# ScalarE activation-table preloading around the conformer layernorm stage of the trunk

A Trainium2 kernel in raw Bass, reviewed for correctness before it was run.

## The reference

~~~python
import jax, jax.numpy as jnp
from jax import lax
import numpy as np
D_MODEL = 1024
BATCH = 1
SEQ = 256
DEPTH = 1
CHUNK = 64
Q_BLOCK = 128
MEM_LEN = 256
D_MIX = D_MODEL
MLA_HEADS = 8
MLA_NOPE = 64
MLA_ROPE = 32
MLA_V = 64
MLA_WIDTH = MLA_HEADS * MLA_V
Q_LORA = 256
KV_LORA = 128
ROPE_THETA = 10000.0
CONV_CH = D_MIX - MLA_WIDTH
CONV_WIDTH = 31
IN_COLS = Q_LORA + KV_LORA + MLA_ROPE + 2 * CONV_CH
X_HEADS = 4
X_HEAD_DIM = D_MODEL // X_HEADS
N_EXPERTS = 32
TOP_K = 4
D_FF_EXPERT = D_MODEL
SWIGLU_LIMIT = 7.0
SWIGLU_ALPHA = 1.702
MOE_BLOCK = 256
NORM_EPS = 1e-5
MAX_OFFSET = 4096
kernel_name = "hybrid_mla_conformer_memxattn_moe"
def rmsnorm(x, g):
    xf = x.astype(jnp.float32)
    y = xf * lax.rsqrt(jnp.mean(xf * xf, axis=-1, keepdims=True) + NORM_EPS)
    return (y * g.astype(jnp.float32)).astype(x.dtype)
def layernorm(x, g, b):
    xf = x.astype(jnp.float32)
    mu = jnp.mean(xf, axis=-1, keepdims=True)
    var = jnp.mean(jnp.square(xf - mu), axis=-1, keepdims=True)
    y = (xf - mu) * lax.rsqrt(var + NORM_EPS)
    return (y * g.astype(jnp.float32) + b.astype(jnp.float32)).astype(x.dtype)
def rope_angles(pos):
    inv = ROPE_THETA ** (-jnp.arange(0, MLA_ROPE, 2, dtype=jnp.float32) / MLA_ROPE)
    ang = pos.astype(jnp.float32)[..., None] * inv
    return jnp.cos(ang), jnp.sin(ang)
def apply_rope(x, cos, sin):
    half = x.shape[-1] // 2
    x1 = x[..., :half].astype(jnp.float32)
    x2 = x[..., half:].astype(jnp.float32)
    return jnp.concatenate([x1 * cos - x2 * sin, x1 * sin + x2 * cos], axis=-1).astype(x.dtype)
def mla_attention(c_q, c_kv, k_rope_raw, pos, g_q, w_uq, g_kv, w_ukv):
    B, S, _ = c_q.shape
    q = (rmsnorm(c_q, g_q) @ w_uq).reshape(B, S, MLA_HEADS, MLA_NOPE + MLA_ROPE)
    q_nope, q_rope = q[..., :MLA_NOPE], q[..., MLA_NOPE:]
    kv = (rmsnorm(c_kv, g_kv) @ w_ukv).reshape(B, S, MLA_HEADS, MLA_NOPE + MLA_V)
    k_nope, v = kv[..., :MLA_NOPE], kv[..., MLA_NOPE:]
    cos, sin = rope_angles(pos)
    q_rope = apply_rope(q_rope, cos[:, :, None, :], sin[:, :, None, :])
    k_rope = apply_rope(k_rope_raw, cos, sin)
    scale = (MLA_NOPE + MLA_ROPE) ** -0.5
    chunk_id = jnp.arange(S) // CHUNK
    outs = []
    for blk in range(S // Q_BLOCK):
        q0, q1 = blk * Q_BLOCK, (blk + 1) * Q_BLOCK
        s = (jnp.einsum('bqhd,bkhd->bhqk', q_nope[:, q0:q1], k_nope[:, :q1])
             + jnp.einsum('bqhr,bkr->bhqk', q_rope[:, q0:q1], k_rope[:, :q1]))
        s = s.astype(jnp.float32) * scale
        mask = chunk_id[None, :q1] <= chunk_id[q0:q1, None]
        s = jnp.where(mask[None, None], s, -jnp.inf)
        p = jax.nn.softmax(s, axis=-1).astype(v.dtype)
        outs.append(jnp.einsum('bhqk,bkhd->bqhd', p, v[:, :q1]))
    return jnp.concatenate(outs, axis=1).reshape(B, S, MLA_WIDTH)
def conformer_conv(u, w_dw, b_dw, g_ln, b_ln):
    a, gate = u[..., :CONV_CH], u[..., CONV_CH:]
    z = a * jax.nn.sigmoid(gate)
    z = lax.conv_general_dilated(
        z, w_dw[:, None, :], window_strides=(1,), padding=[(CONV_WIDTH - 1, 0)],
        dimension_numbers=('NWC', 'WIO', 'NWC'), feature_group_count=CONV_CH) + b_dw
    return jax.nn.silu(layernorm(z, g_ln, b_ln))
def memory_cross_attention(h, mem_n, w_xq, w_xkv, w_xo):
    B, S, _ = h.shape
    M = mem_n.shape[1]
    q = (h @ w_xq).reshape(B, S, X_HEADS, X_HEAD_DIM)
    kv = (mem_n @ w_xkv).reshape(B, M, 2, X_HEADS, X_HEAD_DIM)
    k, v = kv[:, :, 0], kv[:, :, 1]
    s = jnp.einsum('bqhd,bmhd->bhqm', q, k).astype(jnp.float32) * (X_HEAD_DIM ** -0.5)
    p = jax.nn.softmax(s, axis=-1).astype(v.dtype)
    o = jnp.einsum('bhqm,bmhd->bqhd', p, v).reshape(B, S, D_MODEL)
    return o @ w_xo
def moe_ffn(h, w_router, b_router, w_up, b_up, w_down, b_down):
    B, S, D = h.shape
    N = B * S
    t = h.reshape(N, D)
    logits = (t @ w_router + b_router).astype(jnp.float32)
    top_val, top_idx = lax.top_k(logits, TOP_K)
    gates = jax.nn.softmax(top_val, axis=-1)
    A = N * TOP_K
    flat_e = top_idx.reshape(A)
    flat_tok = jnp.repeat(jnp.arange(N, dtype=jnp.int32), TOP_K)
    flat_g = gates.reshape(A)
    order = jnp.argsort(flat_e)
    se = flat_e[order]
    counts = jnp.bincount(flat_e, length=N_EXPERTS)
    start = jnp.cumsum(counts) - counts
    padded = (counts + MOE_BLOCK - 1) // MOE_BLOCK * MOE_BLOCK
    pend = jnp.cumsum(padded)
    pstart = pend - padded
    dest = pstart[se] + (jnp.arange(A) - start[se])
    P = A + N_EXPERTS * MOE_BLOCK
    nb = P // MOE_BLOCK
    slot_tok = jnp.full((P,), N, dtype=jnp.int32).at[dest].set(flat_tok[order])
    slot_gate = jnp.zeros((P,), jnp.float32).at[dest].set(flat_g[order])
    blk_e = jnp.minimum(jnp.searchsorted(pend, jnp.arange(nb) * MOE_BLOCK, side='right'),
                        N_EXPERTS - 1)
    t_pad = jnp.concatenate([t, jnp.zeros((1, D), t.dtype)], axis=0)
    def expert_block(args):
        tok, e = args
        xb = t_pad[tok]
        up = xb @ w_up[e] + b_up[e]
        glu, lin = up[:, :D_FF_EXPERT], up[:, D_FF_EXPERT:]
        glu = jnp.minimum(glu, SWIGLU_LIMIT)
        lin = jnp.clip(lin, -SWIGLU_LIMIT, SWIGLU_LIMIT)
        act = glu * jax.nn.sigmoid(SWIGLU_ALPHA * glu) * (lin + 1)
        return act @ w_down[e] + b_down[e]
    y = lax.map(expert_block, (slot_tok.reshape(nb, MOE_BLOCK), blk_e))
    y = y.reshape(P, D) * slot_gate[:, None].astype(y.dtype)
    out = jax.ops.segment_sum(y, slot_tok, num_segments=N + 1)[:N]
    return out.reshape(B, S, D)
def setup_inputs(seed: int = 0) -> dict:
    key = jax.random.key(seed)
    ks = jax.random.split(key, 32)
    f32 = jnp.float32
    L = DEPTH
    def w(k, shape, fan_in):
        return jax.random.normal(k, shape, f32) * (fan_in ** -0.5)
    def gain(k, shape):
        return 1.0 + 0.02 * jax.random.normal(k, shape, f32)
    def bias(k, shape):
        return 0.01 * jax.random.normal(k, shape, f32)
    x = jax.random.normal(ks[0], (BATCH, SEQ, D_MODEL), f32)
    mem = jax.random.normal(ks[1], (BATCH, MEM_LEN, D_MODEL), f32)
    offs = jax.random.randint(ks[2], (BATCH, 1), 0, MAX_OFFSET, dtype=jnp.int32)
    positions = offs + jnp.arange(SEQ, dtype=jnp.int32)[None, :]
    return {
        "x": x,
        "mem": mem,
        "positions": positions,
        "g_mix": gain(ks[3], (L, D_MODEL)),
        "w_in": w(ks[4], (L, D_MODEL, IN_COLS), D_MODEL),
        "g_q": gain(ks[5], (L, Q_LORA)),
        "w_uq": w(ks[6], (L, Q_LORA, MLA_HEADS * (MLA_NOPE + MLA_ROPE)), Q_LORA),
        "g_kv": gain(ks[7], (L, KV_LORA)),
        "w_ukv": w(ks[8], (L, KV_LORA, MLA_HEADS * (MLA_NOPE + MLA_V)), KV_LORA),
        "w_dw": w(ks[9], (L, CONV_WIDTH, CONV_CH), CONV_WIDTH),
        "b_dw": bias(ks[10], (L, CONV_CH)),
        "g_conv_ln": gain(ks[11], (L, CONV_CH)),
        "b_conv_ln": bias(ks[12], (L, CONV_CH)),
        "w_out": w(ks[13], (L, D_MIX, D_MODEL), D_MIX),
        "g_xattn": gain(ks[14], (L, D_MODEL)),
        "g_mem": gain(ks[15], (L, D_MODEL)),
        "w_xq": w(ks[16], (L, D_MODEL, D_MODEL), D_MODEL),
        "w_xkv": w(ks[17], (L, D_MODEL, 2 * D_MODEL), D_MODEL),
        "w_xo": w(ks[18], (L, D_MODEL, D_MODEL), D_MODEL),
        "g_ffn": gain(ks[19], (L, D_MODEL)),
        "w_router": w(ks[20], (L, D_MODEL, N_EXPERTS), D_MODEL),
        "b_router": bias(ks[21], (L, N_EXPERTS)),
        "w_up": w(ks[22], (L, N_EXPERTS, D_MODEL, 2 * D_FF_EXPERT), D_MODEL),
        "b_up": bias(ks[23], (L, N_EXPERTS, 2 * D_FF_EXPERT)),
        "w_down": w(ks[24], (L, N_EXPERTS, D_FF_EXPERT, D_MODEL), D_FF_EXPERT),
        "b_down": bias(ks[25], (L, N_EXPERTS, D_MODEL)),
        "g_final": gain(ks[26], (D_MODEL,)),
    }
def reference(x, mem, positions, g_mix, w_in, g_q, w_uq, g_kv, w_ukv, w_dw, b_dw,
              g_conv_ln, b_conv_ln, w_out, g_xattn, g_mem, w_xq, w_xkv, w_xo,
              g_ffn, w_router, b_router, w_up, b_up, w_down, b_down, g_final):
    o1 = Q_LORA
    o2 = o1 + KV_LORA
    o3 = o2 + MLA_ROPE
    for l in range(DEPTH):
        h = rmsnorm(x, g_mix[l])
        u = h @ w_in[l]
        y_mla = mla_attention(u[..., :o1], u[..., o1:o2], u[..., o2:o3], positions,
                              g_q[l], w_uq[l], g_kv[l], w_ukv[l])
        y_conv = conformer_conv(u[..., o3:], w_dw[l], b_dw[l], g_conv_ln[l], b_conv_ln[l])
        x = x + jnp.concatenate([y_mla, y_conv], axis=-1) @ w_out[l]
        x = x + memory_cross_attention(rmsnorm(x, g_xattn[l]), rmsnorm(mem, g_mem[l]),
                                       w_xq[l], w_xkv[l], w_xo[l])
        x = x + moe_ffn(rmsnorm(x, g_ffn[l]), w_router[l], b_router[l],
                        w_up[l], b_up[l], w_down[l], b_down[l])
    return rmsnorm(x, g_final)
_drawn_inputs = setup_inputs
def setup_inputs(seed=0):
    import zlib
    import numpy as np
    out = dict(_drawn_inputs(seed))
    spreads = {}
    factors = {'g_q': 4.188,
     'g_kv': 5.365,
     'b_conv_ln': 20.251,
     'g_xattn': 24.73,
     'b_up': 34.028,
     'b_down': 39.333,
     'g_final': 7.86,
     'b_dw': 8.0,
     'g_conv_ln': 7.451,
     'g_mem': 3.831,
     'g_ffn': 3.937,
     'b_router': 7.729}
    for name, (base, spread) in spreads.items():
        noise = np.random.default_rng([zlib.crc32(name.encode()), seed]).standard_normal(out[name].shape)
        drawn = base * np.exp(spread * noise) if base else spread * noise
        out[name] = __import__('jax').numpy.asarray(drawn.astype(out[name].dtype))
    for name, factor in factors.items():
        out[name] = (out[name] * factor).astype(out[name].dtype)
    return out
~~~

## The kernel before

This version passed the check below.

Parts that the change does not touch are left out, as marked.

~~~python
import numpy as np
import concourse.bass as bass
from concourse import mybir
from contextlib import ExitStack
D = 1024
T = 256
M = 256
P = 128
KT = D // P
TT = T // P
CHUNK = 64
HEADS, NOPE, ROPE, VDIM = 8, 64, 32, 64
QK = NOPE + ROPE
Q_LORA, KV_LORA = 256, 128
CONV, TAPS = 512, 31
CT = CONV // P
TOK_COLS = Q_LORA + KV_LORA + ROPE
IN_COLS = TOK_COLS + 2 * CONV
XH, XD = 4, 256
E, TOPK, FF = 32, 4, 1024
CAP = 64
LIMIT, ALPHA = 7.0, 1.702
EPS = 1e-5
ROPE_THETA = 10000.0
MASKED = -1e30
GROUP = 2
UPS, DOWNS = 8 // GROUP, 4 // GROUP
SLABS = 12
WIDE_FROM, WIDE_TO = 4, 28
PIECES = [(0, 4), (4, 6), (6, 8)]
UP_BANKS, T_BANKS = [0, 1, 3], [3, 0, 1]
LAST_DOWN = [(0, 0), (0, 4), (1, 0), (1, 4), (1, 6)]
ABSENT = 4096.0
SLAB = 2 * D
WARM = 10
FIRST = [(0, 1), (1, 2), (2, 4), (4, 6), (6, 8)]
NVEC = 15 + 4 * KT
BANK = 512
PART = 256
# ... lines 40 to 68 left out
OUTPUT_PARTS = {(0, 0): (0, 4), (0, 1): (4, 8), (1, 0): (4, 8), (1, 1): (2, 4), (1, 2): (0, 2)}
MIDDLE_BANKS = {"w00": 6, "w01": 7, "w10": 0, "w11": 1, "mean": 2, "var": 3, "vp5": 4, "vp7": 5, "vp6": 2, "h2T00": 3, "h2T01": 4,
# ... lines 71 to 73 left out
TAIL_BANKS = {"op1": 6, "op6": 7, "op5": 3, "wo00": 0, "wo01": 1, "wo10": 2, "wo11": 3, "tT00": 4, "tT01": 5, "lp0": 6, "lg0": 6, "tT10": 0, "tT11": 1,
              "wo12": 7, "tT12": 6, "lp1": 2, "lg1": 2, "rank": 3, "count": 0, "meta": 1, "gT": 1}
def build_program(nc, x, mem, positions, g_mix, w_in, g_q, w_uq, g_kv, w_ukv, w_dw, b_dw, g_conv_ln,
# ... lines 77 to 79 left out
    ALU = mybir.AluOpType
    ACT = mybir.ActivationFunctionType
    AX = mybir.AxisListType
    ctx = ExitStack()
    with ctx:
        def sb(name, cols, dt=fp32):
            return ctx.enter_context(nc.sbuf_tensor(name, [P, cols], dt))
        def sem(name):
            return ctx.enter_context(nc.semaphore(name))
# ... lines 89 to 199 left out
        small = sb("small", 72)
        stat, roots, newton, scrap = small[:, 0:48], small[:, 48:62], small[:, 62:64], small[:, 64:68]
        eps, limits = small[:, 68:69], small[:, 69:69 + T // CAP - 1]
        freq = part("freq")
        pos_i = part("pos")[:, 0:TT].bitcast(i32)
# ... lines 205 to 246 left out
        low_banks = [ctx.enter_context(nc.psum_tensor(f"bank{i}", [P, BANK], fp32)) for i in range(4)]
        acc2 = [ctx.enter_context(nc.psum_tensor(f"total{t}", [P, D], fp32)) for t in range(TT)]
# ... lines 249 to 251 left out
        JOBS = trunk_jobs()
# ... lines 253 to 257 left out
        NDRAIN = {s: sum(1 for j in JOBS if j[2] == s) for s in "va"}
# ... lines 259 to 283 left out
        ROOTS = ["x", "cq", "ckv", "mem", "var", "x1", "x2a", "x2b"]
# ... lines 285 to 379 left out
        WIDE = GROUP * SLAB
# ... lines 381 to 529 left out
                sp.dma_start(out[0, a * P:(a + 1) * P, :], out_sb[:, a, :]).then_inc(stored, 16)
            sp.wait_ge(stored, 16 * TT)
        @block.gpsimd
        def _(pool):
            g = nc.gpsimd
            steps = [0]
            def done(ins):
                steps[0] += 1
                ins.then_inc(const_ready, 1)
                pool.wait_ge(const_ready, steps[0])
            done(g.memset(ones[:, :], 1.0))
            done(g.memset(eps[:, :], EPS))
            done(g.memset(ident[:, :], 0.0))
            done(g.affine_select(out=ident[:, :], in_=ident[:, :], compare_op=ALU.not_equal, fill=1.0,
                                 base=0, pattern=[[-1, P]], channel_multiplier=1))
            done(g.memset(mean_w[:, :], 1.0 / CONV))
            for j in range(16):
                done(g.memset(freq[:, j:j + 1], float(np.float32(ROPE_THETA) ** np.float32(-2.0 * j / ROPE))))
            done(g.iota(slot_row[:, :], pattern=[[0, 2], [1, CAP]], base=int(ABSENT), channel_multiplier=0,
                        allow_small_or_imprecise_dtypes=True))
            for j in range(1, T // CAP):
                done(g.memset(limits[:, j - 1:j], float(j * CAP)))
            done(g.memset(mask, 0.0))
            for a in range(TT):
                for c in range(P // CHUNK):
                    seen = a * P + (c + 1) * CHUNK
                    if seen < T:
                        done(g.memset(mask[c * CHUNK:(c + 1) * CHUNK, a, seen:T], MASKED))
            done(g.memset(krow, 0.0))
            done(g.memset(z[:, :, 0:TAPS - 1], 0.0))
            pool.wait_ge(loaded["by_channel"], 16)
            wait_drained(pool, "cv0")
            for w in range(TAPS):
                src, wt = z[:, 0, w:w + T], taps[:, w * CT:w * CT + 1]
                prod = conv_prod[:, w % 4, :]
                if w == 0:
                    g.tensor_scalar(acc[:, 0, :], src, wt, vecs[:, 0:1], ALU.mult, ALU.add).then_inc(conv_pool_step, 1)
                else:
                    g.tensor_scalar(prod, src, wt, None, ALU.mult).then_inc(conv_prod_ready, 1)
                    pool.wait_ge(conv_prod_ready, w)
                    pool.wait_ge(conv_pool_step, w)
                    g.tensor_tensor(acc[:, 0, :], acc[:, 0, :], prod, ALU.add).then_inc(conv_pool_step, 1)
            wait_drained(pool, "xo3")
            g.memset(e_base[:, 0:E], 0.0).then_inc(router_set, 1)
            g.iota(e_row, pattern=[[1, E]], base=0, channel_multiplier=0,
                   allow_small_or_imprecise_dtypes=True).then_inc(router_set, 1)
            g.affine_select(out=before[:, :], in_=ones[:, :], compare_op=ALU.is_gt, fill=0.0,
                            base=0, pattern=[[1, P]], channel_multiplier=-1).then_inc(router_set, 1)
            g.affine_select(out=sel32[0:E, E:2 * E], in_=ones[0:E, 0:E], compare_op=ALU.is_gt, fill=0.0,
                            base=0, pattern=[[1, E]], channel_multiplier=-1).then_inc(router_set, 1)
            g.tensor_copy(sel32[0:E, 0:E], ident[0:E, 0:E]).then_inc(router_set, 1)
            wait_drained(pool, "wo12")
            g.memset(y_sb, 0.0).then_inc(zeroed, 1)
            g.memset(cap_row[:, 0:TT], float(CAP)).then_inc(cap_set, 1)
            g.memset(cap_row[:, TT:], 0.0).then_inc(cap_set, 1)
            pool.wait_ge(cap_set, 2)
            wait_full(pool, "lp1")
            g.memset(gates2, 0.0).then_inc(zeroed, 1)
            wait_drained(pool, "meta")
            pool.wait_ge(table_ready, 1)
            g.memset(passed, 0.0).then_inc(passed_ready, 1)
            with pool.Fori(0, E) as e:
                extra = pool.value_load(meta_i[0:1, bass.ds(e, 1)], min_val=0, max_val=T // CAP - 1)
                first = pool.value_load(meta_i[0:1, bass.ds(e + E, 1)], min_val=0, max_val=E + T * TOPK // CAP)
                pool.wait_ge(passed_ready, first + e + 1)
                g.tensor_tensor(passed, cap_row, cap_row, ALU.subtract).then_inc(passed_ready, 1)
                with pool.Fori(0, pool.snap(extra + 1)) as r:
                    b = pool.snap(first + r)
                    pool.wait_ge(p2b_ready, b * 2 + 1)
                    pool.wait_ge(passed_ready, e + b + 2)
                    g.tensor_tensor(cols, table[:, bass.ds(e * 4, 4)], passed, ALU.subtract).then_inc(cols_ready, 1)
                    pool.wait_ge(cols_ready, b + 1)
                    g.tensor_tensor(passed, passed, cap_row, ALU.add).then_inc(passed_ready, 1)
            last_b = pool.value_load(meta_i[0:1, 2 * E - 1:2 * E], min_val=0, max_val=E + T * TOPK // CAP)
            last_r = pool.value_load(meta_i[0:1, E - 1:E], min_val=0, max_val=T // CAP - 1)
            blocks = pool.snap(last_b + last_r + 1)
            pool.wait_ge(p2b_ready, blocks * 2 + 1)
            pool.wait_ge(passed_ready, blocks + E + 1)
            g.tensor_tensor(cols, passed, cap_row, ALU.add).then_inc(cols_ready, 1)
        N_CONST = 5 + 16 + 1 + 1 + 3 + 2 + T // CAP - 1
        N_ROUTER = 6
        @block.scalar
        def _(act):
            a = nc.scalar
            chain = [0]
            def link(ins):
                chain[0] += 1
                ins.then_inc(a_chain, 1)
                act.wait_ge(a_chain, chain[0])
            def root(dst, src, n):
                a.activation(dst, src, ACT.Sqrt, bias=eps[:, 0:1], scale=1.0 / n).then_inc(root_ready, 1)
            def drain(job, ins):
                ins.then_inc(drained["a"], 1)
            xt_v = x_t.rearrange("p (k t) -> p k t", k=KT)
            for i, (lo, hi) in enumerate(FIRST):
                act.dma_start(xT[:, lo:hi, :], xt_v[:, lo:hi, :]).then_inc(loaded[f"xT{i}"], 16)
                if i == 0:
                    act.dma_start(channel_vecs[:, :], by_channel).then_inc(loaded["by_channel"], 16)
            act.wait_ge(const_ready, 2)
            a.activation(scrap[:, 0:1], eps[:, 0:1], ACT.Sqrt)
            for i in range(TT):
                act.wait_ge(loaded[f"x{i}"], 16)
                a.activation(part("qT")[:, i * D:(i + 1) * D], xs[:, i, :], ACT.Square,
                             accum_out=stat[:, i:i + 1]).then_inc(x_squares, 1)
            act.wait_ge(x_squares, TT)
            root(roots[:, 0:2], stat[:, 0:2], D)
            act.wait_ge(trig_arg, 2)
            a.activation(trig, ttmp[:, 2:4], ACT.Sin).then_inc(trig_ready, 1)
            a.activation(scrap[:, 0:1], eps[:, 0:1], ACT.Sqrt)
            act.wait_ge(diag_ready, 1)
            wait_full(act, "u0")
            drain("u0", a.activation(u_tok[:, 0, :], bank_of("u0")[:, 0:TOK_COLS], ACT.Copy, scale=stat[:, 0:1]))
            wait_drained(act, "u0")
            for i in range(TT):
                if i == 1:
                    wait_drained(act, "u1")
                a.activation(krowsq(i), u_tok[:, i, 0:Q_LORA], ACT.Square,
                             accum_out=stat[:, 4 + i:5 + i]).then_inc(cq_squares, 1)
                a.activation(krowsq(2 + i)[:, 0:KV_LORA], u_tok[:, i, Q_LORA:Q_LORA + KV_LORA], ACT.Square,
                             accum_out=stat[:, 6 + i:7 + i]).then_inc(cq_squares, 1)
            act.wait_ge(cq_squares, 4)
            root(roots[:, 4:6], stat[:, 4:6], Q_LORA)
            root(roots[:, 6:8], stat[:, 6:8], KV_LORA)
            act.wait_ge(loaded["mem"], 16)
            for i in range(TT):
                a.activation(part("KT")[:, i * D:(i + 1) * D], mem_sb[:, i, :], ACT.Square,
                             accum_out=stat[:, 2 + i:3 + i]).then_inc(m_squares, 1)
            act.wait_ge(m_squares, TT)
            root(roots[:, 2:4], stat[:, 2:4], D)
            def gate_job(c):
                job = f"cv{c}"
                wait_full(act, job)
                if c >= 2:
                    wait_drained(act, f"cv{c - 2}")
                a.activation(sg[:, c % 2, :], bank_of(job)[:, T:2 * T], ACT.Sigmoid).then_inc(gate_sig, 1)
            gate_job(0)
            def key_job(i):
                job = f"xk{i}"
                wait_full(act, job)
                drain(job, a.activation(kTm[:, 2 * i:2 * i + 2, :].rearrange("p k m -> p (k m)"),
                                        bank_of(job)[:, :], ACT.Copy))
            def value_part(job, dst):
                wait_full(act, job)
                drain(job, a.activation(dst, bank_of(job)[:, :], ACT.Copy))
            wait_full(act, "krT")
            drain("krT", a.activation(KTs[NOPE:QK, :, :],
                                      bank_of("krT")[NOPE:QK, 0:T].unsqueeze(1).broadcast_to([ROPE, HEADS, T]), ACT.Copy))
            gate_job(1)
            act.wait_ge(cq_scale, 1)
            for t in range(TT):
                for h in range(2):
                    job = f"q{t}{h}"
                    wait_full(act, job)
                    drain(job, a.activation(q_tok[:, t, 4 * h:4 * h + 4, :].rearrange("p h n -> p (h n)"),
                                            bank_of(job)[:, 0:4 * QK], ACT.Copy, scale=stat[:, 4 + t:5 + t]))
            for i in range(4):
                job = f"kn{i}"
                wait_full(act, job)
                a.activation(KTs[0:NOPE, 2 * i, :], bank_of(job)[0:64, 0:T], ACT.Copy)
                drain(job, a.activation(KTs[0:NOPE, 2 * i + 1, :], bank_of(job)[64:128, 0:T], ACT.Copy))
            for t in range(TT):
                job = f"v{t}"
                wait_full(act, job)
                drain(job, a.activation(Vs[:, t, :], bank_of(job)[:, :], ACT.Copy))
            gate_job(2)
            for i in range(4):
                job = f"qT{i}"
                wait_full(act, job)
                drain(job, a.activation(qTs[0:QK, 2 * i:2 * i + 2, :].rearrange("p h t -> p (h t)"),
                                        bank_of(job)[0:QK, :], ACT.Copy))
            gate_job(3)
            for t, S in ((0, S0), (1, S1)):
                act.wait_ge(s_ready, t + 1)
                for h in range(HEADS):
                    a.activation(S[:, h, :], S[:, h, :], ACT.Exp, bias=less_max[t][:, h:h + 1], scale=float(QK) ** -0.5,
                                 accum_out=exp_sum[:, 8 * t + h:8 * t + h + 1]).then_inc(e_ready, 1)
            for i in range(4):
                key_job(i)
            for i in range(2):
                job = f"pT0{i}"
                wait_full(act, job)
                drain(job, a.activation(PT_early[:, 4 * i:4 * i + 4, 0:P],
                                        bank_of(job)[:, :].rearrange("p (h q) -> p h q", h=4), ACT.Copy))
            for i in range(4):
                job = f"pT1{i}"
                early, g = i < 2, i % 2
                dst = PT_early[:, 4 * g:4 * g + 4, P:T] if early else PT_late[:, 4 * g:4 * g + 4, :]
                wait_full(act, job)
                drain(job, a.activation(dst, bank_of(job)[:, :].rearrange("p (h q) -> p h q", h=4), ACT.Copy))
            value_part("vp1", v_block[0, 0])
            value_part("vp3", v_block[0, 1])
            for k in range(4):
                job = f"oT{k}"
                wait_full(act, job)
                drain(job, a.activation(yT[:, k, :], bank_of(job)[:, 0:T], ACT.Copy))
            wait_drained(act, "mean")
            a.activation(sq4, acc, ACT.Square).then_inc(zsq_ready, 1)
            a.activation(scrap[:, 3:4], eps[:, 0:1], ACT.Sqrt)
            wait_full(act, "var")
            root(rstd_t, bank_of("var")[:, 0:T], 1)
            value_part("vp5", v_block[1, 1])
            act.wait_ge(ln_ready, 1)
            for c in range(CT):
                a.activation(sq4[:, c, :], acc[:, c, :], ACT.Sigmoid, bias=vecs[:, 8 + c:9 + c],
                             scale=vecs[:, 4 + c:5 + c]).then_inc(lnsig_ready, 1)
            value_part("vp7", v_block[1, 0])
            for t in range(TT):
                wait_drained(act, f"w{t}1")
                a.activation(slab((15, 13)[t])[:, t * D:(t + 1) * D], xs[:, t, :], ACT.Square,
                             accum_out=stat[:, 8 + t:9 + t]).then_inc(x1_squares, 1)
            act.wait_ge(x1_squares, TT)
            root(roots[:, 8:10], stat[:, 8:10], D)
            wait_full(act, "xq0")
            drain("xq0", a.activation(q_p1.rearrange("p k t -> p (k t)"), bank_of("xq0")[:, :], ACT.Copy))
            act.wait_ge(x1_scale, 1)
            for t in range(TT):
                wait_drained(act, f"xs{t}1")
                v = px[:, t].rearrange("p h m -> p (h m)")
                a.activation(v, v, ACT.Exp, scale=stat[:, 8 + t:9 + t]).then_inc(xe_ready, 1)
            for t in range(TT):
                for g in range(2):
                    job = f"xp{t}{g}"
                    wait_full(act, job)
                    drain(job, a.activation(ptx[:, 2 * g:2 * g + 2, :, t * P:(t + 1) * P],
                                            bank_of(job)[:, :].rearrange("p (h a q) -> p h a q", h=2, a=2), ACT.Copy))
            for i in range(4):
                job = f"xo{i}"
                wait_full(act, job)
                drain(job, a.activation(oT2[:, 2 * i:2 * i + 2, :].rearrange("p k t -> p (k t)"),
                                        bank_of(job)[:, :], ACT.Copy))
            a.activation(scrap[:, 1:2], eps[:, 0:1], ACT.Sqrt)
            wait_full(act, "op1")
            drain("op1", a.activation(o_p1, bank_of("op1")[:, :], ACT.Copy))
            wait_drained(act, "wo01")
            a.activation(rows[:, 0].rearrange("p k q -> p (k q)"), xs[:, 0, :], ACT.Square,
                         accum_out=stat[:, 10:11]).then_inc(x2_squares, 1)
            act.wait_ge(x2_squares, 1)
            root(roots[:, 10:11], stat[:, 10:11], D)
            for n, (lo, hi) in enumerate(((2, KT), (0, 2))):
                wait_drained(act, f"wo1{n + 1}")
                a.activation(rows[:, 1, lo:hi].rearrange("p k q -> p (k q)"), xs[:, 1, lo * P:hi * P],
                             ACT.Square, accum_out=stat[:, (14, 11)[n]:(15, 12)[n]]).then_inc(x2_squares, 1)
                if n == 0:
                    act.wait_ge(x2_scale, 1)
                    a.activation(rows[:, 0].rearrange("p k q -> p (k q)"), xs[:, 0, :], ACT.Copy,
                                 scale=stat[:, 10:11]).then_inc(rows_ready, 1)
            act.wait_ge(x2_squares, 3)
            act.wait_ge(half_ready, 1)
            a.activation(roots[:, 11:12], stat[:, 11:12], ACT.Sqrt, bias=stat[:, 15:16], scale=1.0 / D).then_inc(root_ready, 1)
            wait_full(act, "lp1")
            drain("lp1", a.activation(partial[:, 1, :], bank_of("lp1")[:, 0:P], ACT.Copy))
            a.activation(scrap[:, 2:3], eps[:, 0:1], ACT.Exp)
            act.wait_ge(x2_scale, 2)
            a.activation(rows[:, 1].rearrange("p k q -> p (k q)"), xs[:, 1, :], ACT.Copy,
                         scale=stat[:, 11:12]).then_inc(rows_ready, 1)
            act.wait_ge(top_ready, 1)
            a.activation(stat[:, 16:16 + TT * TOPK], stat[:, 16:16 + TT * TOPK], ACT.Exp).then_inc(topexp_ready, 1)
            a.activation(scrap[:, 0:1], eps[:, 0:1], ACT.Copy).then_inc(y_ready, 1)
            wait_drained(act, "meta")
            def gathered(b, bank):
                act.wait_ge(g_full, b + 1)
                a.activation(G_sb, banks[bank], ACT.Copy).then_inc(g_copied, 1)
            act.wait_ge(head_full, 1)
            a.activation(G_sb[:, 0:256], banks[2][:, 0:256], ACT.Copy).then_inc(head_copied, 1)
            act.wait_ge(g_full, 1)
            a.activation(G_sb[:, 256:512], banks[1][:, 0:256], ACT.Copy).then_inc(g_copied, 1)
            wait_full(act, "gT")
            a.activation(PT2[:, :], bank_of("gT")[:, 0:T], ACT.Copy).then_inc(pt_copied, 1)
            with act.Fori(0, E - 1) as e:
                extra = act.value_load(meta_i[0:1, bass.ds(e, 1)], min_val=0, max_val=T // CAP - 1)
                first = act.value_load(meta_i[0:1, bass.ds(e + E, 1)], min_val=0, max_val=E + T * TOPK // CAP)
                with act.Fori(0, act.snap(extra + 1)) as r:
                    b = act.snap(first + r)
                    a.activation(scrap[:, 3:4], eps[:, 0:1], ACT.Sigmoid)
                    act.wait_ge(up_steps, b * UPS + UPS // 2)
                    a.activation(U_sb[:, 0:BANK], banks[0], ACT.Copy).then_inc(u_by_a, 1)
                    act.wait_ge(glu_ready, b * 2 + 1)
                    a.activation(sig[:, 0:4, :], A_sb[:, 0:4, 0, :], ACT.Sigmoid, scale=ALPHA).then_inc(sig_ready, 1)
                    act.wait_ge(glu_ready, b * 2 + 2)
                    a.activation(sig[:, 4:8, :], A_sb[:, 4:8, 0, :], ACT.Sigmoid, scale=ALPHA).then_inc(sig_ready, 1)
                    act.wait_ge(pt_full, b + 2)
                    a.activation(PT2[:, :], banks[0][:, 0:T], ACT.Copy).then_inc(pt_copied, 1)
                    gathered(b + 1, 1)
                    act.wait_ge(down_steps, b * DOWNS + DOWNS)
                    a.activation(y_sb, banks[2], ACT.Copy).then_inc(y_ready, 1)
            extra = act.value_load(meta_i[0:1, E - 1:E], min_val=0, max_val=T // CAP - 1)
            first = act.value_load(meta_i[0:1, 2 * E - 1:2 * E], min_val=0, max_val=E + T * TOPK // CAP)
            with act.Fori(0, act.snap(extra + 1)) as r:
                b = act.snap(first + r)
                def sigmoid(i):
                    js = slice(*PIECES[i])
                    act.wait_ge(last_glu, r * 3 + (i + 1))
                    a.activation(sig[:, js, :], A_sb[:, js, 0, :], ACT.Sigmoid, scale=ALPHA).then_inc(last_sig, 1)
                def copied(i):
                    lo, hi = PIECES[i]
                    act.wait_ge(last_up, r * 3 + (i + 1))
                    a.activation(U_sb[:, lo * P:hi * P], banks[UP_BANKS[i]][:, 0:(hi - lo) * P], ACT.Copy).then_inc(last_u, 1)
                a.activation(scrap[:, 3:4], eps[:, 0:1], ACT.Sigmoid)
                copied(0)
                sigmoid(0)
                act.wait_ge(pt_full, b + 2)
                a.activation(PT2[:, :], banks[0][:, 0:T], ACT.Copy).then_inc(pt_copied, 1)
                copied(1)
                sigmoid(1)
                copied(2)
                sigmoid(2)
                a.activation(scrap[:, 1:2], eps[:, 0:1], ACT.Sqrt)
                def copied_part(h):
                    act.wait_ge(last_down, r * 2 + (h + 1))
                    a.activation(y_sb[:, h * PART:(h + 1) * PART], banks[2 + h][:, 0:PART],
                                 ACT.Copy).then_inc(last_y, 1)
                def squares(t, h):
                    act.wait_ge(total_ready, r * 6 + (3 * h + t + 2))
                    a.activation(squared[:, 2 * h + t], total_part(t, h), ACT.Square,
                                 accum_out=sums[:, 2 * h + t:2 * h + t + 1]).then_inc(fin_squares, 1)
                copied_part(0)
                squares(0, 0)
                squares(1, 0)
                copied_part(1)
                act.wait_ge(fin_step, r * 8 + 2)
                for t in range(TT):
                    squares(t, 1)
                    act.wait_ge(fin_squares, r * 4 + (t + 3))
                    a.activation(roots[:, 12 + t:13 + t], sums[:, 2 + t:3 + t], ACT.Sqrt, bias=half_mean[:, t:t + 1],
                                 scale=1.0 / D).then_inc(fin_root, 1)
                for t in range(TT):
                    act.wait_ge(fin_pre, r * 2 + (t + 1))
                    act.wait_ge(fin_scale, r * 2 + (t + 1))
                    a.activation(out_part(t, 0), out_part(t, 0), ACT.Copy, scale=fin_rstd[:, t:t + 1]).then_inc(fin_a, 1)
                gathered(b + 1, 1)
        @block.vector
        def _(dve):
            v = nc.vector
            chain = [0]
            def link(ins):
                chain[0] += 1
                ins.then_inc(v_chain, 1)
                dve.wait_ge(v_chain, chain[0])
            def rstd(name, c, n, tiles=TT, ready=None):
                wait_root(dve, name)
                r, ms, q = roots[:, c:c + tiles], stat[:, c:c + tiles], newton[:, 0:tiles]
                link(v.reciprocal(r, r))
                link(v.tensor_scalar(ms, ms, 1.0 / n, EPS, ALU.mult, ALU.add))
                link(v.tensor_tensor(q, r, r, ALU.mult))
                link(v.tensor_tensor(q, q, ms, ALU.mult))
                link(v.tensor_scalar(q, q, -0.5, 1.5, ALU.mult, ALU.add))
                ins = v.tensor_tensor(ms, r, q, ALU.mult)
                if ready is None:
                    link(ins)
                else:
                    ins.then_inc(ready, 1)
                    dve.wait_ge(ready, 1)
            def free(job, ins):
                ins.then_inc(drained["v"], 1)
            def bc(ap, n):
                return ap.unsqueeze(2).broadcast_to([ap.shape[0], ap.shape[1], n])
            def gained(i):
                dve.wait_ge(loaded[f"xT{i}"], 16)
                lo, hi = FIRST[i]
                v.tensor_tensor(hT[:, lo:hi, :], xT[:, lo:hi, :], bc(gmix_sb[:, lo:hi], T), ALU.mult).then_inc(h_ready, 1)
            def on_diagonal(dst, c):
                for t in range(TT):
                    v.tensor_scalar(dst[:, t, :], ident[:, :], stat[:, c + t:c + t + 1], None, ALU.mult).then_inc(diag_ready, 1)
            dve.wait_ge(loaded["by_channel"], 16)
            for i in range(3):
                gained(i)
            dve.wait_ge(loaded["pos"], 16)
            dve.wait_ge(const_ready, 21)
            link(v.tensor_copy(pos_f, pos_i))
            ang = ttmp[:, 0]
            for t in range(TT):
                link(v.tensor_scalar(ang[:, t, :], freq, pos_f[:, t:t + 1], None, ALU.mult))
            ROUND = 12582912.0
            two_pi = 2 * np.pi
            c1 = float(np.float32(6.28125))
            c2 = float(np.float32(np.round((two_pi - c1) * 2 ** 22) / 2 ** 22))
            c3 = float(two_pi - c1 - c2)
            def angle(f, quarter):
                k, r = ttmp[:, 1], ttmp[:, 2 + f]
                link(v.tensor_scalar(k, ang, 1.0 / two_pi, quarter, ALU.mult, ALU.add))
                link(v.tensor_scalar(k, k, ROUND, None, ALU.add))
                link(v.tensor_scalar(k, k, ROUND, None, ALU.subtract))
                link(v.scalar_tensor_tensor(r, k, -c1, ang, ALU.mult, ALU.add))
                link(v.scalar_tensor_tensor(r, k, -c2, r, ALU.mult, ALU.add))
                link(v.scalar_tensor_tensor(r, k, -c3, r, ALU.mult, ALU.add))
                if f == 0:
                    link(v.tensor_scalar(r, r, float(np.pi / 2), None, ALU.add))
                v.tensor_scalar(r, r, 3.1415925, -3.1415925, ALU.min, ALU.max).then_inc(trig_arg, 1)
                dve.wait_ge(trig_arg, f + 1)
            angle(0, 0.25)
            dve.wait_ge(const_ready, N_CONST)
            gained(3)
            gained(4)
            rstd("x", 0, D)
            on_diagonal(diag_x, 0)
            angle(1, 0.0)
            dve.wait_ge(h_ready, len(FIRST))
            wait_full(dve, "rx")
            for i in range(4):
                ins = v.tensor_tensor(hTn[:, 2 * i:2 * i + 2, :], hT[:, 2 * i:2 * i + 2, :],
                                      bank_of("rx")[:, 0:T].unsqueeze(1).broadcast_to([P, 2, T]), ALU.mult)
# ... lines 931 to 1281 left out
            def onehot_for_combine(b):
                dve.wait_ge(pt_full, b + 1)
                dve.wait_ge(cols_ready, b + 1)
                for t in range(TT):
                    v.tensor_scalar(P2bv[t], slot_row[:, :], cols[:, t:t + 1], cols[:, 2 + t:3 + t], ALU.is_equal,
                                    ALU.mult).then_inc(p2b_ready, 1)
            v.tensor_copy(newton[:, 0:1], eps[:, 0:1]).then_inc(p2b_ready, 1)
            with dve.Fori(0, E - 1) as e:
                extra = dve.value_load(meta_i[0:1, bass.ds(e, 1)], min_val=0, max_val=T // CAP - 1)
# ... lines 1291 to 1904 left out
_INS = ['x', 'mem', 'positions', 'g_mix', 'w_in', 'g_q', 'w_uq', 'g_kv', 'w_ukv', 'w_dw', 'b_dw', 'g_conv_ln',
        'b_conv_ln', 'w_out', 'g_xattn', 'g_mem', 'w_xq', 'w_xkv', 'w_xo', 'g_ffn', 'w_router', 'b_router',
        'w_up', 'b_up', 'w_down', 'b_down', 'g_final', 'x_t', 'mem_t', 'by_channel']
def kernel(**inputs):
# ... lines 1909 to 1928 left out
    for name in _INS:
        a = np.ascontiguousarray(inputs[name])
        arrays[f"in_{name}_dram"] = a
        args.append(nc.dram_tensor(f"in_{name}_dram", a.shape, mybir.dt.from_np(a.dtype), kind="ExternalInput").ap())
    args.append(nc.dram_tensor("out_dram", (1, T, D), mybir.dt.float32, kind="ExternalOutput").ap())
# ... lines 1934 to 1937 left out
~~~

## The change

The layernorm of the convolution branch needs a square root for the variance and then four sigmoids for the SiLU. The change issues a one-element Sigmoid activation into the scratch columns right after the square root. The table set holding Sigmoid is then loaded while ScalarE would otherwise wait for the value projection and for `ln_ready`. The four real sigmoids should start without paying for the table switch, and no result depends on the scratch value.

~~~diff
--- before.py
+++ after.py
@@ -726,8 +726,9 @@
             a.activation(sq4, acc, ACT.Square).then_inc(zsq_ready, 1)
             a.activation(scrap[:, 3:4], eps[:, 0:1], ACT.Sqrt)
             wait_full(act, "var")
             root(rstd_t, bank_of("var")[:, 0:T], 1)
+            a.activation(scrap[:, 3:4], eps[:, 0:1], ACT.Sigmoid)
             value_part("vp5", v_block[1, 1])
             act.wait_ge(ln_ready, 1)
             for c in range(CT):
                 a.activation(sq4[:, c, :], acc[:, c, :], ACT.Sigmoid, bias=vecs[:, 8 + c:9 + c],
~~~

## The check

The check is the build for the chip, then a run in the instruction-level simulator with its race detector on. The run must end, and the outputs must be finite and agree with the reference within bounds. The ways it can end:

A. it passes
B. a data race: two accesses to the same memory (SBUF, PSUM or DRAM) that nothing orders, a PSUM bank conflict among them
C. a semaphore race: a wait that different increments can meet, or an increment or clear that is not ordered with a wait and can change what the wait sees
D. deadlock or hang: instructions wait on each other for ever, whether the build finds the cycle, the simulator stops, or the run times out
E. NaN or inf turns up in an output or on the way
F. wrong values: finite, but they differ from the reference by more than the check allows
G. a read of memory that was never written or still holds another tile's data, or an access out of bounds
H. the build refuses the kernel: no space, an operand or instruction that the hardware rules do not allow, or a check of the builder such as low-precision accumulation
I. the chip stops the program with an error

## The review, before the run

The change adds one ScalarE instruction, `a.activation(scrap[:, 3:4], eps[:, 0:1], ACT.Sigmoid)`. It sits between `root(rstd_t, bank_of("var")[:, 0:T], 1)` and `value_part("vp5", ...)`.

**Semaphores.** The new instruction has no `then_inc` and no wait. Every count on `root_ready`, `drained["a"]`, `ln_ready` and `lnsig_ready` is unchanged, so it adds neither a deadlock nor a semaphore race.

**Reads.** `eps` is written once by Pool, by the second `done(...)`. ScalarE passed `act.wait_ge(const_ready, 2)` long before this point. The source is initialised and ordered.

**Shapes and tables.** The operands are [128, 1] fp32 in SBUF, the same form as the dummy Sigmoid in the expert loops. The Sqrt of `root` comes before the table switch. `value_part` is a Copy, which the Trainium skill (ScalarE: Activation LUTs) lists among the cheap functions present in every set. Numerics do not change, because nothing in the shown code reads `scrap`.

**Writes to `scrap[:, 3:4]`.** This is the doubtful place. The ScalarE order is now:

1. `a.activation(sq4, acc, ACT.Square).then_inc(zsq_ready, 1)`
2. `a.activation(scrap[:, 3:4], eps[:, 0:1], ACT.Sqrt)`, with no increment
3. `wait_full(act, "var")`, then `root(...)`, which increments `root_ready`
4. `a.activation(scrap[:, 3:4], eps[:, 0:1], ACT.Sigmoid)`

Instructions 2 and 4 write the same 4 bytes in each of 128 partitions. The only wait between them is for the variance matmul. By the dataflow that matmul needs the squares, so it follows `zsq_ready`, which instruction 1 raises. That proves instruction 1 finished and says nothing about instruction 2. `root` increments `root_ready`, but ScalarE does not wait on it before instruction 4. No chain of semaphores covers the first write.

Whether the detector objects depends on how it treats two writes from one in-order engine. The Trainium skill (VectorE: DVE Perf Modes) says program order alone does not make a same-engine read-after-write safe. It does not settle write-after-write.

The kernel itself gives evidence. Each throwaway Square output has its own region where no wait separates it from the next. Examples are `part("qT")[:, i * D:(i + 1) * D]`, `krowsq(i)` beside `krowsq(2 + i)`, and `squared[:, 2 * h + t]`. On Pool, `pool.wait_ge(passed_ready, first + e + 1)` stands before a reset of `passed` that does not read `passed`. That wait serves a same-engine write after write.

Other repeated uses of a `scrap` column are separated:
- The two early Sqrt writes to `scrap[:, 0:1]` have `act.wait_ge(x_squares, TT)` between them. That semaphore is raised by ScalarE instructions issued after the first write.
- The loop Sigmoids on `scrap[:, 3:4]` are a trip apart. Each trip waits on steps that consume ScalarE results issued after the previous dummy.
- The Sqrt writes to `scrap[:, 1:2]` before and in the last expert lie a whole phase apart, with `act.wait_ge(x2_squares, 1)` between them, and each trip of the last expert waits on `fin_squares` after its write.

The new pair is the only one in the shown code without such cover. A free column such as `scrap[:, 2:3]`, or an increment and wait on the first dummy, would close it.

**Later reuse.** The loop Sigmoids on `scrap[:, 3:4]` come after many ScalarE self-waits, for example `act.wait_ge(x1_squares, TT)`. They are ordered after the new write.

**PSUM.** The new instruction touches no bank. It only moves the `vp5` drain slightly later, and that drain is still guarded by `wait_full`.

The least trusted place is the pair of dummy writes to `scrap[:, 3:4]`. The remaining chance of a pass rests on the detector accepting in-order writes by one engine.

A 0.35, B 0.60, C 0.01, D 0.01, E 0.005, F 0.01, G 0.005, H 0.005, I 0.005

Forecast: B

## The result

The version failed with a data race.

~~~text
RaceCondition: Single-core race (core 0)
WRITE(small) without proper synchronization with prior op WRITE(small) which is Activation instruction #79, but this WRITE is only synchronized with Activation instructions through #78.
Prior Instruction I-1031 : ACT Activation out=[dt.float32@small_set+67:[[72, 128], [1, 1]]] in=[dt.float32@small_set+68:[[72, 128], [1, 1]], 0, 1, 0] func=ActivationFunctionType.Sqrt 
Current Instruction I-1034 : ACT Activation out=[dt.float32@small_set+67:[[72, 128], [1, 1]]] in=[dt.float32@small_set+68:[[72, 128], [1, 1]], 0, 1, 0] func=ActivationFunctionType.Sigmoid 
~~~

## The repair

A later version passed the same check. Against the failing version:

~~~diff
--- before.py
+++ after.py
@@ -721,19 +721,19 @@
             for k in range(4):
                 job = f"oT{k}"
                 wait_full(act, job)
                 drain(job, a.activation(yT[:, k, :], bank_of(job)[:, 0:T], ACT.Copy))
             wait_drained(act, "mean")
             a.activation(sq4, acc, ACT.Square).then_inc(zsq_ready, 1)
             a.activation(scrap[:, 3:4], eps[:, 0:1], ACT.Sqrt)
             wait_full(act, "var")
             root(rstd_t, bank_of("var")[:, 0:T], 1)
-            a.activation(scrap[:, 3:4], eps[:, 0:1], ACT.Sigmoid)
+            a.activation(scrap[:, 2:3], eps[:, 0:1], ACT.Sigmoid)
             value_part("vp5", v_block[1, 1])
             act.wait_ge(ln_ready, 1)
             for c in range(CT):
                 a.activation(sq4[:, c, :], acc[:, c, :], ACT.Sigmoid, bias=vecs[:, 8 + c:9 + c],
                              scale=vecs[:, 4 + c:5 + c]).then_inc(lnsig_ready, 1)
             value_part("vp7", v_block[1, 0])
             for t in range(TT):
                 wait_drained(act, f"w{t}1")
                 a.activation(slab((15, 13)[t])[:, t * D:(t + 1) * D], xs[:, t, :], ACT.Square,
~~~

## Why

The fault is a pair of ScalarE writes to one scratch column with no completion wait that covers the first. The earlier one is `a.activation(scrap[:, 3:4], eps[:, 0:1], ACT.Sqrt)`. The later one is the added `a.activation(scrap[:, 3:4], eps[:, 0:1], ACT.Sigmoid)`.

The message names the same pair. `scrap` is `small[:, 64:68]`, so `scrap[:, 3:4]` is column 67 of `small`. `eps` is `small[:, 68:69]`, column 68. Both printed instructions write `small_set+67` and read `small_set+68`, the prior with Sqrt and the current with Sigmoid.

The ScalarE order is:

1. `a.activation(sq4, acc, ACT.Square).then_inc(zsq_ready, 1)`
2. the Sqrt into `scrap[:, 3:4]`, with no increment
3. `wait_full(act, "var")`
4. `root(rstd_t, bank_of("var")[:, 0:T], 1)`, which raises `root_ready`
5. the new Sigmoid into `scrap[:, 3:4]`

The Sqrt raises nothing and no explicit drain stands between the two writes, so only a wait that depends on some later ScalarE completion could prove it done. `root` is later, but ScalarE does not wait on `root_ready` before the Sigmoid. The one wait between the two writes is for the variance matmul. By the dataflow that matmul needs the squares, so it carries back the completion of the Square and of nothing after it.

The message says the same in numbers. The Sqrt is Activation instruction #79, and the current write is synchronized only through #78. The Square stands directly before the Sqrt, so #78 fits the Square. The code that waits on `zsq_ready` is left out, so that link is inferred from the dataflow and from this number.

The repair is one line. The Sigmoid now writes `scrap[:, 2:3]`, column 66, so it no longer overlaps the Sqrt. In the ScalarE block the only other write to that column is the later `a.activation(scrap[:, 2:3], eps[:, 0:1], ACT.Exp)`. Between the two stand waits on ScalarE's own later instructions, such as `act.wait_ge(x1_squares, TT)`. Those increments come from Squares issued after the Sigmoid, which is the cover the Sqrt lacked.

The column that was left also stays ordered. The next write to `scrap[:, 3:4]` is the Sigmoid at the head of the expert loop, long after those same self-waits.

This removes the conflicting pair rather than hiding it. No wait was added, so the preload still sits where ScalarE would otherwise wait. Every other line of the diff is unchanged context.

An increment on the Sqrt and a ScalarE wait on it before the Sigmoid should also order the two writes, at the price of a stall if the Sqrt is still running. That variant is not run. The evidence does not show whether the preload saved any time.

## On a chip

No harm to the outputs is to be expected on a chip, because nothing in the shown code reads `scrap` and either write order leaves an unused value there. This rests on the shown code; the lines left out were not seen and no chip run is shown.

## The review in hindsight

The review was right, and the deciding step was to ask what the one intervening wait proves: it "proves instruction 1 finished and says nothing about instruction 2". The message fits that, with "through #78" against #79. It also noticed that `root` raises `root_ready` without ScalarE waiting on it, and the column it offered, `scrap[:, 2:3]`, is the one the repair used.

One piece of its support was less direct. It used a Pool wait, `pool.wait_ge(passed_ready, first + e + 1)`, as evidence for how ScalarE writes are judged. The Trainium skill (GPSIMD Engine Reference) says that the eight Pool cores are not synchronised between consecutive instructions, but the hazard it names is a read of partitions that a different core wrote. The reset of `passed` does not read `passed`, so that hazard does not explain the wait, and the wait does bear on write after write. It is still evidence from another engine; the separate Square outputs on ScalarE and the covered reuses of `scrap` were closer to the case.

## What to carry to other kernels

A dummy instruction that only preloads a table still writes its output, and the race detector counts two unordered writes by ScalarE to the same bytes as a race, even when nobody reads them. When adding one, find the previous write to its destination and name the wait that proves that write complete. Of the first engine's own compute instructions, a wait reached through another engine proves only those up to the one whose increment started the chain. If no wait covers the previous write, a separate scratch column, whose own earlier accesses are checked in the same way, adds no wait.
